# A change to a kernel

A Trainium2 kernel in raw Bass. Each change is traced through the code before it is run; then its result is given, and at the end why.

## The inputs

From the reference program:

~~~python
D_MODEL = 1024
BATCH = 1
SEQ = 512
DEPTH = 1
DEC_BATCH = 1
DEC_SEQ = 1024
PAST_LEN = 128
MIX_DIM = D_MODEL
POOL_WINDOWS = (2, 4, 8, 16)
N_POOL_GROUPS = len(POOL_WINDOWS)
POOL_DIM = MIX_DIM // 2
POOL_GROUP_DIM = POOL_DIM // N_POOL_GROUPS
N_HEADS = 8
QK_NOPE_DIM = 64
QK_ROPE_DIM = 32
V_HEAD_DIM = 64
ATTN_DIM = N_HEADS * V_HEAD_DIM
Q_LORA_RANK = 384
KV_LORA_RANK = 256
ROPE_THETA = 10000.0
Q_BLOCK = 128
IN_PROJ_DIM = POOL_DIM + Q_LORA_RANK + KV_LORA_RANK + QK_ROPE_DIM
N_EXPERTS = 16
CAPACITY_FACTOR = 2
FFN_HIDDEN = 512
LN_EPS = 1e-5
RMS_EPS = 1e-6
DEEPNORM_ALPHA = (2.0 * DEPTH) ** 0.25
DEEPNORM_BETA = (8.0 * DEPTH) ** -0.25
kernel_name = "hybrid_pool_mla_expert_choice_encoder"
_drawn_inputs = setup_inputs
def setup_inputs(seed: int = 0) -> dict:
    key = jax.random.key(seed)
    ks = jax.random.split(key, 24)
    f32 = jnp.float32
    L = DEPTH
    def nrm(k, shape, scale):
        return jax.random.normal(k, shape, f32) * scale
    return {
        "x_prompt": jax.random.normal(ks[0], (BATCH, SEQ, D_MODEL), f32),
        "x_sample": jax.random.normal(ks[1], (DEC_BATCH, DEC_SEQ, D_MODEL), f32),
        "ln_in_g": 1.0 + nrm(ks[2], (D_MODEL,), 0.02),
        "ln_in_b": nrm(ks[3], (D_MODEL,), 0.02),
        "w_in": nrm(ks[4], (L, D_MODEL, IN_PROJ_DIM), D_MODEL ** -0.5),
        "w_pool": nrm(ks[5], (L, N_POOL_GROUPS, POOL_GROUP_DIM, POOL_GROUP_DIM), POOL_GROUP_DIM ** -0.5),
        "pool_scale": 1.0 + nrm(ks[6], (L, POOL_DIM), 0.1),
        "q_norm_g": 1.0 + nrm(ks[7], (L, Q_LORA_RANK), 0.02),
        "w_uq": nrm(ks[8], (L, Q_LORA_RANK, N_HEADS * (QK_NOPE_DIM + QK_ROPE_DIM)), Q_LORA_RANK ** -0.5),
        "kv_norm_g": 1.0 + nrm(ks[9], (L, KV_LORA_RANK), 0.02),
        "w_ukv": nrm(ks[10], (L, KV_LORA_RANK, N_HEADS * (QK_NOPE_DIM + V_HEAD_DIM)), KV_LORA_RANK ** -0.5),
        "w_o": nrm(ks[11], (L, MIX_DIM, D_MODEL), MIX_DIM ** -0.5 * DEEPNORM_BETA),
        "ln1_g": 1.0 + nrm(ks[12], (L, D_MODEL), 0.02),
        "ln1_b": nrm(ks[13], (L, D_MODEL), 0.02),
        "w_router": nrm(ks[14], (L, D_MODEL, N_EXPERTS), D_MODEL ** -0.5),
        "w_gate": nrm(ks[15], (L, N_EXPERTS, D_MODEL, FFN_HIDDEN), D_MODEL ** -0.5),
        "w_up": nrm(ks[16], (L, N_EXPERTS, D_MODEL, FFN_HIDDEN), D_MODEL ** -0.5),
        "w_down": nrm(ks[17], (L, N_EXPERTS, FFN_HIDDEN, D_MODEL), FFN_HIDDEN ** -0.5 * DEEPNORM_BETA),
        "ln2_g": 1.0 + nrm(ks[18], (L, D_MODEL), 0.02),
        "ln2_b": nrm(ks[19], (L, D_MODEL), 0.02),
    }
def setup_inputs(seed=0):
    import zlib
    import numpy as np
    out = dict(_drawn_inputs(seed))
    spreads = {}
    factors = {'ln_in_b': 2.879,
     'q_norm_g': 8.0,
     'kv_norm_g': 8.0,
     'ln2_g': 24.351,
     'ln2_b': 23.88,
     'pool_scale': 4.472,
     'ln1_g': 2.677,
     'ln1_b': 3.73}
    for name, (base, spread) in spreads.items():
        noise = np.random.default_rng([zlib.crc32(name.encode()), seed]).standard_normal(out[name].shape)
        drawn = base * np.exp(spread * noise) if base else spread * noise
        out[name] = __import__('jax').numpy.asarray(drawn.astype(out[name].dtype))
    for name, factor in factors.items():
        out[name] = (out[name] * factor).astype(out[name].dtype)
    return out
~~~

## The kernel

This version passes the check below. Parts that the changes do not touch are left out, as marked.

~~~python
from contextlib import ExitStack
import concourse.bass as bass
from concourse import mybir
import numpy as np
F32, F32R, U32, I32 = mybir.dt.float32, mybir.dt.float32r, mybir.dt.uint32, mybir.dt.int32
ALU, ACT, AX = mybir.AluOpType, mybir.ActivationFunctionType, mybir.AxisListType
P = 128
D = 1024
S_SAMPLE, S_PROMPT = 1024, 512
T = S_SAMPLE + S_PROMPT
N_TILES = T // P
SAMPLE_TILES = S_SAMPLE // P
POOL_WINDOWS = (2, 4, 8, 16)
POOL_DIM, GROUP = 512, 128
N_HEADS, NOPE, ROPE, V_DIM = 8, 64, 32, 64
QK = NOPE + ROPE
Q_RANK, KV_RANK = 384, 256
# ... lines 18 to 22 left out
SCALE = 1.0 / float(np.sqrt(QK))
KD = D // P
QT_, KVT_ = Q_RANK // P, KV_RANK // P
# ... lines 26 to 28 left out
    def sb(self, name, shape, dt=F32):
        return self.ctx.enter_context(self.nc.sbuf_tensor(name, shape, dt))
    def ps(self, name, shape=(P, 512)):
        return self.ctx.enter_context(self.nc.psum_tensor(name, list(shape), F32))
    def sem(self, name):
        self.sems.append(self.ctx.enter_context(self.nc.semaphore(name)))
        return self.sems[-1]
# ... lines 36 to 45 left out
def three_passes(nc, out, a_hi, a_lo, b_hi, b_lo, first, last):
    nc.tensor.matmul(out, a_hi, b_hi, start=first, stop=False)
    nc.tensor.matmul(out, a_hi, b_lo, start=False, stop=False)
    return nc.tensor.matmul(out, a_lo, b_hi, start=False, stop=last)
def wait_carrier(nc, cell):
    nc.vector.memset(cell[:, :], 0.0)
def f32(ap):
    return ap.bitcast(F32)
def phase_project(nc, ident, dram):
    with ExitStack() as ctx:
        m = Scope(nc, ctx)
        x_in = m.sb("x_in", [P, 2, D])
        x0 = m.sb("x0", [P, 2, D])
# ... lines 59 to 61 left out
        RING = 5
# ... lines 63 to 71 left out
        mean_sq, rms = m.sb("lat_mean_sq", [P, 2, 2]), m.sb("lat_rms", [P, 2, 2])
        lat = m.sb("lat_scaled", [P, 2, Q_RANK + KV_RANK])
# ... lines 74 to 85 stand in the diff
        ps_qr, ps_kv = m.ps("ps_latT_q_rope"), m.ps("ps_latT_kv")
        x_loaded = [m.sem(f"a_x_loaded{s}") for s in range(2)]
        consts_loaded, ln_loaded = m.sem("a_consts_loaded"), m.sem("a_ln_loaded")
        w_loaded = [m.sem(f"a_w_loaded{s}") for s in range(RING)]
# ... lines 90 to 95 left out
        lat_done, sq_done, rms_eps, rms_done = m.sem("a_lat_done"), m.sem("a_sq_done"), m.sem("a_rms_eps"), m.sem("a_rms_done")
# ... lines 97 to 104 stand in the diff
        N_BLOCKS = N_TILES // 2
        PAIRS = N_BLOCKS // 2
# ... lines 107 to 111 left out
        def _(sp):
            def load_x(rows, s):
                sp.dma_start(x_in[:, s, :], rows).then_inc(x_loaded[s], 16)
# ... lines 115 to 139 left out
            def step(i, rows_of_tile, last=False):
                for b in range(2):
# ... lines 142 to 146 left out
                    for s in range(2):
                        sp.wait_ge(x0_done, 2 * j + s + 1)
                        sp.dma_start(dram["x0"][bass.ds((2 * j + s) * P, P), :], x0[:, s, :]).then_inc(x0_stored[s], 16)
# ... lines 150 to 163 stand in the diff
                step(i, rows_known, last=i == PAIRS - 1)
# ... lines 165 to 172 stand in the diff
            pool.memset(eps[:, 0:1], LN_EPS).then_inc(filled, 1)
            pool.memset(eps[:, 1:3], RMS_EPS).then_inc(filled, 1)
            pool.memset(k_rope[:, :, :], 0.0).then_inc(filled, 1)
            def reciprocal_std(j, s):
                pool.wait_ge(stats_done, 2 * j + s + 1)
                pool.tensor_tensor(rstd[:, s:s + 1], moments[:, s, 1:2], eps[:, 0:1], ALU.add).then_inc(eps_added, 1)
# ... lines 179 to 210 left out
        def _(act):
# ... lines 212 to 233 left out
            def copy_u(j, h):
                act.wait_ge(u_done, 2 * j + h + 1)
                act.wait_ge(u_stored, 16 * j)
                act.activation(uT[:, 2 * h:2 * h + 2, :], ps_u[h][:, :].rearrange("p (g t) -> p g t", g=2),
# ... lines 238 to 250 stand in the diff
                    for s in range(2):
# ... lines 252 to 262 left out
        def _(dve):
# ... lines 264 to 282 left out
            def rest_x0T(j, s, slot):
                for h in range(2):
                    dve.wait_ge(tr_hi_done, 2 * (2 * j + s) + h + 1)
                    hi = x0T_hi[slot][:, 4 * h:4 * h + 4, s * P:(s + 1) * P]
# ... lines 287 to 289 left out
            def scale_latents(j, s, position):
# ... lines 291 to 298 left out
                sin = rope_sin[:, bass.ds(position, 1), :].rearrange("p a c -> p (a c)")
                nc.vector.tensor_tensor(kr_cos[:, s, :], raw, cos, ALU.mult).then_inc(kr_products, 1)
# ... lines 301 to 307 stand in the diff
                    nc.vector.tensor_tensor(both[:, :, h * half:(h + 1) * half], a, b, ALU.add).then_inc(lat_scaled, 1)
# ... lines 309 to 323 stand in the diff
            dve.wait_ge(ln_loaded, 32)
            for s in range(2):
                normalise(0, s)
            for c in range(KD + KVT_):
                dve.wait_ge(w_hi_done, c + 1)
                if c < KD:
                    nc.vector.tensor_tensor(w_lo[:, c, :], w_raw[:, c % RING, :], f32(w_hi[:, c, :]),
                                            ALU.subtract).then_inc(w_lo_done, 1)
# ... lines 332 to 337 left out
            def step(i, positions, last=False):
                for b in range(2):
# ... lines 340 to 348 left out
                    for s in range(2):
                        if s:
                            scale_latents(j, 1, positions + 2 * b + 1)
# ... lines 352 to 357 stand in the diff
        @block.tensor
        def _(pe):
# ... lines 360 to 369 left out
            def latents(j, s, slot):
                t = 2 * j + s
                pe.wait_ge(tr_lo_done, 4 * j + 2 * s + 2)
                pe.wait_ge(lat_scaled, 4 * t)
# ... lines 374 to 380 stand in the diff
                        a_hi, a_lo = (x[slot][:, k, s * P:(s + 1) * P] for x in (x0T_hi, x0T_lo))
                        last = three_passes(nc, ps_lat[h][:, 0:c1 - c0], a_hi, a_lo,
# ... lines 383 to 393 left out
            def transpose_latents(j, s):
# ... lines 395 to 401 stand in the diff
                nc.tensor.transpose(ps_qr[:, Q_RANK:Q_RANK + P], k_rope[:, s, :], ident[:, :])
                for k in range(KVT_):
# ... lines 404 to 406 left out
            def values(j, s):
                if isinstance(j, int) or s == 0:
# ... lines 409 to 415 stand in the diff
                transpose_x0(0, s)
# ... lines 417 to 438 left out
def phase_attention(nc, ident, dram):
    with ExitStack() as ctx:
        m = Scope(nc, ctx)
        BLK = 512
        PAIRS, BLOCKS, UNITS = N_HEADS // 2, 6, 12
        steps = [(b, [t]) if b % 3 < 2 else (b, [2 * t, 2 * t + 1])
                 for b in range(BLOCKS) for t in range(4 if b % 3 < 2 else 2)]
        STEPS, HALVES = len(steps), 2 * len(steps)
# ... lines 447 to 453 stand in the diff
        def output_parts(n):
            return [(u, part) for u in range(UNITS) for part in range(2 if u in SPLIT else 1) if last_step[u] + 2 + part == n]
# ... lines 456 to 462 left out
        def half_place(n, h):
            k, x = (0, h) if is_prompt(n) else (4 * h, steps[n][1][0] % 2)
            return slice(None), slice(k, k + 4), slice(x * P, (x + 1) * P)
        qn_hi, qn_lo = m.sb("qn_hi", [P, QT_, T], F32R), m.sb("qn_lo", [P, QT_, T], F32R)
# ... lines 467 to 475 stand in the diff
        neg_max = m.sb("neg_max", [P, 2, 2])
        row_sum, inv_sum = m.sb("row_sum", [P, 4]), m.sb("inv_sum", [P, 2, N_TILES])
# ... lines 478 to 486 left out
        inv_count = m.sb("inv_count", [P, S_SAMPLE])
        ps_s = [m.ps(f"ps_scores{s}", (P, 1024)) for s in range(2)]
# ... lines 489 to 504 stand in the diff
            m.sem("b_" + x) for x in ("o_done", "inv_done", "o_low_copied", "o_added"))
        inv_stored = [m.sem(f"b_inv_stored{h}") for h in range(2)]
# ... lines 507 to 529 stand in the diff
        block = ctx.enter_context(nc.Block())
        @block.sync
        def _(sp):
# ... lines 533 to 568 stand in the diff
                        with nc.allow_non_contiguous_dma("a float per row, once a head"):
                            sp.dma_start(of_head.rearrange("h (t p) -> p (h t)", p=P), inv_sum[:, head, :]).then_inc(inv_stored[head], 16)
# ... lines 571 to 577 left out
        def _(pool):
# ... lines 579 to 581 left out
            for start, n in ((0, S_SAMPLE), (S_SAMPLE, S_PROMPT)):
# ... lines 583 to 587 left out
                for g, window in enumerate(POOL_WINDOWS):
# ... lines 589 to 595 left out
                    src, dst, other = u_in, sum_a, sum_b
                    pool.tensor_tensor(dst[:, 1:width], u_in[:, 0:width - 1], u_in[:, 1:width], ALU.add).then_inc(window_step, 1)
                    steps += 1
                    reach, size = 1, 2
                    while size < window:
                        src, dst, other = dst, other, dst
                        half = size // 2
                        lo, hi = reach + half, width - (reach - 1) - half
# ... lines 604 to 606 left out
                        reach, size = lo, 2 * size
# ... lines 608 to 614 left out
                    pool.dma_start(dram["dT"][g * GROUP:(g + 1) * GROUP, start:start + n], dst[:, body]).then_inc(d_stored, 16)
            pool.wait_ge(d_stored, 16 * loads)
        @block.scalar
        def _(act):
            def round_weights(i):
                act.wait_ge(wk_loaded, 32 * (i + 1))
                act.wait_ge(k_done, 3 * i)
                act.activation(wk_hi[:, :, :], wk_raw[:, :, :, :].rearrange("p t h c -> p t (h c)"), ACT.Copy).then_inc(w_hi_done, 1)
                act.wait_ge(wq_widened, 4 * (i + 1))
# ... lines 624 to 640 stand in the diff
            def round_probsT(i, n):
                unit = unit_of[n]
                for h in range(2):
                    act.wait_ge(o_done, UNITS * i + max(unit - 1, 0))
                    act.wait_ge(t_done, HALVES * i + 2 * n + h + 1)
                    act.activation(pT_hi[unit % 2][half_place(n, h)], ps_t[h][:, :].rearrange("p (k t) -> p k t", t=P),
                                   ACT.Copy).then_inc(t_hi_done, 1)
# ... lines 648 to 656 left out
            def copy_low(i, unit):
                act.wait_ge(o_done, UNITS * i + unit + 1)
                act.wait_ge(o_added, UNITS * i + unit)
                act.activation(o_low[:, :], ps_o[V_DIM:P, 0:2 * P], ACT.Copy).then_inc(o_low_copied, 1)
            def round_keys(i, blocks=range(3)):
                for blk in blocks:
                    act.wait_ge(k_done, 3 * i + blk + 1)
# ... lines 664 to 673 stand in the diff
                        copy_low(i, unit)
                    if n:
                        round_probsT(i, n - 1)
                    ahead = next_block(i, n, last)
                    in_block = n - first_step[steps[n][0]]
# ... lines 679 to 690 stand in the diff
                round_probsT(i, STEPS - 1)
                if not last:
                    round_keys(i + 1, (0, 1))
                copy_low(i, UNITS - 2)
# ... lines 695 to 705 stand in the diff
        @block.vector
        def _(dve):
            def widen_weights(i):
                dve.wait_ge(wq_loaded, 16 * (i + 1))
                dve.wait_ge(w_lo_done, 2 * i)
                half = ROPE // 2
                for dst, src, size in ((0, NOPE, ROPE), (ROPE, NOPE + half, half), (ROPE + half, NOPE, half), (2 * ROPE, 0, NOPE)):
                    nc.vector.tensor_copy(wq_wide[:, :, :, dst:dst + size], wq_raw[:, :, :, src:src + size]).then_inc(wq_widened, 1)
            def rest_weights(i):
                dve.wait_ge(w_hi_done, 2 * i + 1)
                nc.vector.tensor_tensor(wk_lo[:, :, :], wk_raw[:, :, :, :].rearrange("p t h c -> p t (h c)"),
                                        f32(wk_hi[:, :, :]), ALU.subtract).then_inc(w_lo_done, 1)
                dve.wait_ge(w_hi_done, 2 * i + 2)
                nc.vector.tensor_tensor(wq_lo[:, :, :, :], wq_wide[:, :, :, :], f32(wq_hi[:, :, :, :]),
# ... lines 720 to 739 stand in the diff
            def maximum(i, n):
# ... lines 741 to 745 left out
            def rest_probsT(i, n):
                unit, tiles = unit_of[n], slice(steps[n][1][0], steps[n][1][-1] + 1)
# ... lines 748 to 751 left out
                for h in range(2):
                    dve.wait_ge(t_hi_done, HALVES * i + 2 * n + h + 1)
                    at = half_place(n, h)
                    nc.vector.tensor_tensor(pT_lo[unit % 2][at], ps_t[h][:, :].rearrange("p (k t) -> p k t", t=P),
                                            f32(pT_hi[unit % 2][at]), ALU.subtract).then_inc(t_lo_done, 1)
            def divide(i, unit):
                b = unit // 2
                dve.wait_ge(o_low_copied, UNITS * i + unit + 1)
                dve.wait_ge(o_stored[b % 2], 16 * (3 * i + b // 2))
                nc.vector.tensor_tensor(o_out[:, b % 2, o_cols(unit)], ps_o[0:V_DIM, 0:2 * P], o_low[:, :], ALU.add).then_inc(o_added, 1)
            def rest_keys(i, blocks=range(3)):
                for blk in blocks:
                    for head in range(2):
                        dve.wait_ge(k_hi_done, 6 * i + 2 * blk + 2)
# ... lines 766 to 790 stand in the diff
                    if ahead and in_block == 0:
# ... lines 792 to 799 stand in the diff
                        rest_weights(i + 1)
                divide(i, UNITS - 3)
# ... lines 802 to 813 left out
        def _(pe):
            def key_block(i, blk):
                if blk == 0:
                    pe.wait_ge(w_lo_done, 2 * i + 2)
                for k in range(KVT_):
                    cols = slice(blk * BLK, (blk + 1) * BLK)
                    last = three_passes(nc, ps_k[blk], wk_hi[:, k, :], wk_lo[:, k, :], kvn_hi[:, k, cols], kvn_lo[:, k, cols],
                                        k == 0, k == KVT_ - 1)
                last.then_inc(k_done, 1)
            def query_block(i, b):
                head, blk = b // 3, b % 3
                if b == 0:
# ... lines 826 to 831 stand in the diff
                                        qn_hi[:, k, cols], qn_lo[:, k, cols], k == 0, k == QT_ - 1)
                last.then_inc(q_done, 1)
# ... lines 834 to 840 stand in the diff
                    t, key = (tiles[x], S_SAMPLE) if is_prompt(n) else (tiles[0], x * BLK)
                    rows, cols = slice(t * P, (t + 1) * P), slice(key, key + BLK)
# ... lines 843 to 845 left out
            def transpose_probs(i, n):
                for h in range(2):
                    pe.wait_ge(exp_done, STEPS * i + n + 1)
                    pe.wait_ge(t_lo_done, HALVES * i + max(2 * n + h - 1, 0))
                    for k in range(4):
                        last = nc.tensor.transpose(ps_t[h][:, k * P:(k + 1) * P],
                                                   probs[:, n % 2, (4 * h + k) * P:(4 * h + k + 1) * P], ident[:, :])
                    last.then_inc(t_done, 1)
# ... lines 854 to 861 stand in the diff
                for k in range(part * nk // parts, (part + 1) * nk // parts):
                    both = v_parts[:, start // P + k, head, :, :].rearrange("p a v -> p (a v)")
                    nc.tensor.matmul(ps_o[:, 0:2 * P], both, pT_hi[unit % 2][:, k, :], start=k == 0, stop=False)
# ... lines 865 to 883 stand in the diff
                        outputs(i, unit, part)
# ... lines 885 to 895 left out
class ExpertWeights:
    CHUNK, HALF, N_CHUNKS = 2048, FFN // 2, 6
# ... lines 898 to 900 left out
        self.dram = dram
        self.raw = m.sb("w_raw", [P, self.N_CHUNKS, self.CHUNK])
        self.hi = [m.sb(f"w_hi{c}", [P, self.CHUNK], F32R) for c in range(self.EARLY)]
        self.lo = [m.sb(f"w_lo{c}", [P, self.CHUNK], F32R) for c in range(self.EARLY)]
        self.loaded = [m.sem(f"expert_loaded{c}") for c in range(self.N_CHUNKS)]
        self.hi_done, self.lo_done = m.sem("expert_hi_done"), m.sem("expert_lo_done")
    def load(self, sp, e, c):
        if c in self.DOWN:
            rows = slice((c - 4) * 2 * P, (c - 3) * 2 * P)
            src = self.dram["w_down"][bass.ds(e, 1), rows, :].rearrange("e (k p) d -> p (e k) d", p=P)
            dst = self.raw[:, c, :].rearrange("p (k d) -> p k d", d=D)
        else:
            w = self.dram["w_gate" if c in self.GATE else "w_up"]
            cols = slice(c // 2 * self.HALF, (c // 2 + 1) * self.HALF)
            src = w[bass.ds(e, 1), :, cols].rearrange("e (k p) f -> p (e k) f", p=P)
            dst = self.raw[:, c, :].rearrange("p (k f) -> p k f", f=self.HALF)
        sp.dma_start(dst, src).then_inc(self.loaded[c], 16)
def phase_mix(nc, ident, dram, route, experts):
    with ExitStack() as ctx:
# ... lines 920 to 927 left out
        x0, x1, acc = m.sb("x0_again", [P, 2, D]), m.sb("x1", [P, 2, D]), m.sb("acc_out", [P, 2, D])
# ... lines 929 to 935 left out
        SAMPLE_ROWS, PROMPT_ROWS, ROWS = slice(0, N_EXPERTS), slice(32, 32 + N_EXPERTS), 32 + N_EXPERTS
# ... lines 937 to 965 left out
        JOIN = sum(a + b for a, b in EARLY_TOPK.values())
# ... lines 967 to 1296 left out
        self.nc, self.dram = nc, dram
        rows = experts.raw[:, :, :].rearrange("p c (h d) -> p (c h) d", d=D)
# ... lines 1299 to 1303 left out
        self.loaded, self.stored = [m.sem(f"e_loaded{b}") for b in range(self.SLOTS)], [m.sem(f"e_stored{b}") for b in range(self.SLOTS)]
# ... lines 1305 to 1314 left out
        def step(i, dst, first_row, last=False):
# ... lines 1316 to 1337 left out
        def step(i, last=False):
# ... lines 1339 to 1373 left out
        def step(i, last=False):
# ... lines 1375 to 1387 left out
def phase_experts(nc, ident, dram, route, experts):
    with ExitStack() as ctx:
        m = Scope(nc, ctx)
        CS, CP = CAP_SAMPLE, CAP_PROMPT
        N = CS + CP
        FT = FFN // P
        CHUNK, HALF, N_CHUNKS = experts.CHUNK, experts.HALF, experts.N_CHUNKS
        GATE, UP, DOWN = experts.GATE, experts.UP, experts.DOWN
        raw, loaded = experts.raw, experts.loaded
# ... lines 1397 to 1683 left out
def constants():
    inv = (1.0 / (np.float32(10000.0) ** (np.arange(0, ROPE, 2, dtype=np.float32) / np.float32(ROPE)))).astype(np.float32)
# ... lines 1686 to 1688 left out
    q_table = np.concatenate([cos, cos, -sin, sin, np.ones((S_SAMPLE, NOPE))], axis=1).T * SCALE
# ... lines 1690 to 1701 left out
INPUTS = {
# ... lines 1703 to 1706 left out
    "w_gate": (N_EXPERTS, D, FFN), "w_up": (N_EXPERTS, D, FFN), "w_down": (N_EXPERTS, FFN, D),
# ... lines 1708 to 1714 stand in the diff
    dram = {}
    for name, shape in INPUTS.items():
        dram[name] = nc.dram_tensor("in_" + name, shape, F32, kind="ExternalInput").ap()
    for name, a in constants().items():
        dram[name] = nc.dram_tensor("in_" + name, a.shape, F32, kind="ExternalInput").ap()
    for name, shape in SCRATCH.items():
        dram[name] = nc.dram_tensor("scratch_" + name, shape, F32).ap()
    dram["y_prompt"] = nc.dram_tensor("y_prompt", (S_PROMPT, D), F32, kind="ExternalOutput").ap()
    dram["y_sample"] = nc.dram_tensor("y_sample", (S_SAMPLE, D), F32, kind="ExternalOutput").ap()
    with ExitStack() as ctx:
# ... lines 1725 to 1727 left out
        with nc.Block() as block:
            @block.gpsimd
            def _(pool):
# ... lines 1731 to 1755 left out
~~~

## The check

Each version is built for the chip and then run in the instruction-level simulator with its race detector on. The run must end, and the outputs must be finite and agree with the reference within bounds. A version can fail by a data race, a semaphore race, a deadlock, NaN or inf, wrong values, a read of memory that it has not written, or a refusal by the build. The simulator fills memory that was never written with NaN and refuses most reads of bytes that still belong to an earlier tile.

## Change 1, to the kernel above

~~~diff
--- before.py
+++ after.py
@@ -74,12 +74,14 @@
         rope_cos, rope_sin = m.sb("rope_cos", [P, SAMPLE_TILES, ROPE]), m.sb("rope_sin", [P, SAMPLE_TILES, ROPE])
         kr_cos, kr_sin = m.sb("kr_cos", [P, 2, ROPE]), m.sb("kr_sin", [P, 2, ROPE])
         k_rope = m.sb("k_rope_twice", [P, 2, P])
+        KR = 2 * ROPE
         q_g, kv_g = m.sb("q_norm_gain", [P, QT_]), m.sb("kv_norm_gain", [P, KVT_])
         qT, kvT = m.sb("qT", [P, QT_, 2 * P]), m.sb("kvT", [P, KVT_, 2 * P])
-        kvT_hi, kvT_lo = m.sb("kvT_hi", [P, 2, KVT_, P], F32R), m.sb("kvT_lo", [P, 2, KVT_, P], F32R)
-        krT = m.sb("krT", [P, 2 * P])
+        qT_hi, qT_lo = m.sb("qT_hi", [P, QT_, 2 * P], F32R), m.sb("qT_lo", [P, QT_, 2 * P], F32R)
+        kvT_hi, kvT_lo = m.sb("kvT_hi", [P, KVT_, 2 * P], F32R), m.sb("kvT_lo", [P, KVT_, 2 * P], F32R)
+        krT_hi, krT_lo = m.sb("krT_hi", [KR, 2 * P], F32R), m.sb("krT_lo", [KR, 2 * P], F32R)
         uT = m.sb("uT", [P, 4, 2 * P])
-        v_out = m.sb("v_out", [P, 2, 512])
+        v_out = m.sb("v_out", [P, 2, N_HEADS, 2, V_DIM], F32R)
         ps_tr = [m.ps(f"ps_transpose{b}") for b in range(2)]
         ps_lat = [m.ps(f"ps_lat{b}") for b in range(2)]
         ps_u = [m.ps(f"ps_u{b}") for b in range(2)]
@@ -97,8 +99,9 @@
         lat_scaled, kr_products = m.sem("a_lat_scaled"), m.sem("a_kr_products")
         u_done, u_copied, u_stored = m.sem("a_u_done"), m.sem("a_u_copied"), m.sem("a_u_stored")
         latT_done, latT_scaled = m.sem("a_latT_done"), m.sem("a_latT_scaled")
-        kr_copied, kv_hi_done, kv_lo_done = m.sem("a_kr_copied"), m.sem("a_kv_hi_done"), m.sem("a_kv_lo_done")
-        v_done, v_copied = m.sem("a_v_done"), m.sem("a_v_copied")
+        kv_hi_done, kv_lo_done = m.sem("a_kv_hi_done"), m.sem("a_kv_lo_done")
+        kr_hi_done, kr_lo_done, q_hi_done, q_lo_done = (m.sem("a_" + x) for x in ("kr_hi_done", "kr_lo_done", "q_hi_done", "q_lo_done"))
+        v_done, v_hi_done, v_lo_done = m.sem("a_v_done"), m.sem("a_v_hi_done"), m.sem("a_v_lo_done")
         v_stored = [m.sem(f"a_v_stored{s}") for s in range(2)]
         q_stored, kv_stored, kr_stored = m.sem("a_q_stored"), m.sem("a_kv_stored"), m.sem("a_kr_stored")
         filled = m.sem("a_filled")
@@ -150,14 +153,18 @@
                     cols = bass.ds(j * 2 * P, 2 * P)
                     sp.wait_ge(u_copied, 2 * j + 2)
                     sp.dma_start(dram["uT"].rearrange("(g p) t -> p g t", p=P)[:, :, cols], uT[:, :, :]).then_inc(u_stored, 16)
-                    sp.wait_ge(latT_scaled, 4 * j + 4)
-                    sp.dma_start(dram["qT"].rearrange("(g p) t -> p g t", p=P)[:, :, cols], qT[:, :, :]).then_inc(q_stored, 16)
-                    sp.dma_start(dram["kvT"].rearrange("(g p) t -> p g t", p=P)[:, :, cols], kvT[:, :, :]).then_inc(kv_stored, 16)
-                    sp.wait_ge(kr_copied, 2 * j + 2)
-                    sp.dma_start(dram["krT"][:, cols], krT[:, :]).then_inc(kr_stored, 16)
+                    sp.wait_ge(kv_lo_done, 2 * j + 2)
+                    sp.wait_ge(kr_lo_done, 2 * j + 2)
+                    for part, kv, kr in (("hi", kvT_hi, krT_hi), ("lo", kvT_lo, krT_lo)):
+                        sp.dma_start(dram["kvT_" + part].rearrange("(g p) t -> p g t", p=P)[:, :, cols], f32(kv[:, :, :])).then_inc(kv_stored, 16)
+                        sp.dma_start(dram["krT_" + part][:, cols], f32(kr[:, :])).then_inc(kr_stored, 16)
+                    sp.wait_ge(q_lo_done, 2 * j + 2)
+                    for part, q in (("hi", qT_hi), ("lo", qT_lo)):
+                        sp.dma_start(dram["qT_" + part].rearrange("(g p) t -> p g t", p=P)[:, :, cols], f32(q[:, :, :])).then_inc(q_stored, 16)
                     for s in range(2):
-                        sp.wait_ge(v_copied, 2 * j + s + 1)
-                        sp.dma_start(dram["v"][bass.ds((2 * j + s) * P, P), :], v_out[:, s, :]).then_inc(v_stored[s], 16)
+                        sp.wait_ge(v_lo_done, 2 * j + s + 1)
+                        sp.dma_start(dram["v"][bass.ds((2 * j + s) * P, P), :],
+                                     f32(v_out[:, s, :, :, :].rearrange("p h a v -> p (h a v)"))).then_inc(v_stored[s], 16)
             with sp.Fori(0, PAIRS - 2) as i:
                 step(i, lambda t: dram["x_sample"][bass.ds(t * P, P), :])
             for i in range(PAIRS - 2, PAIRS):
@@ -165,8 +172,9 @@
             for s in range(2):
                 sp.wait_ge(x0_stored[s], 16 * N_BLOCKS)
                 sp.wait_ge(v_stored[s], 16 * N_BLOCKS)
-            for sem in (u_stored, q_stored, kv_stored, kr_stored):
-                sp.wait_ge(sem, 16 * N_BLOCKS)
+            sp.wait_ge(u_stored, 16 * N_BLOCKS)
+            for sem in (q_stored, kv_stored, kr_stored):
+                sp.wait_ge(sem, 32 * N_BLOCKS)
         @block.gpsimd
         def _(pool):
             pool.memset(half_neg[:, :], -0.5).then_inc(filled, 1)
@@ -238,13 +246,17 @@
                                ACT.Copy).then_inc(u_copied, 1)
             def copy_latT(j, s):
                 act.wait_ge(latT_scaled, 2 * (2 * j + s) + 2)
-                act.activation(kvT_hi[:, s, :, :], kvT[:, :, s * P:(s + 1) * P], ACT.Copy).then_inc(kv_hi_done, 1)
-                act.wait_ge(kr_stored, 16 * j)
-                act.activation(krT[:, s * P:(s + 1) * P], ps_qr[:, Q_RANK:Q_RANK + P], ACT.Copy).then_inc(kr_copied, 1)
+                cols = slice(s * P, (s + 1) * P)
+                act.wait_ge(kv_stored, 32 * j)
+                act.activation(kvT_hi[:, :, cols], kvT[:, :, cols], ACT.Copy).then_inc(kv_hi_done, 1)
+                act.wait_ge(kr_stored, 32 * j)
+                act.activation(krT_hi[:, cols], ps_qr[0:KR, Q_RANK:Q_RANK + P], ACT.Copy).then_inc(kr_hi_done, 1)
+                act.wait_ge(q_stored, 32 * j)
+                act.activation(qT_hi[:, :, cols], qT[:, :, cols], ACT.Copy).then_inc(q_hi_done, 1)
             def copy_v(j, s):
                 act.wait_ge(v_done, 2 * j + s + 1)
                 act.wait_ge(v_stored[s], 16 * j)
-                act.activation(v_out[:, s, :], ps_lat[s][:, :], ACT.Copy).then_inc(v_copied, 1)
+                act.activation(v_out[:, s, :, 0, :], ps_lat[s][:, :].rearrange("p (h v) -> p h v", v=V_DIM), ACT.Copy).then_inc(v_hi_done, 1)
             def step(i, last=False):
                 for b in range(2):
                     j = 2 * i + b
@@ -301,7 +313,7 @@
                 nc.vector.tensor_tensor(kr_sin[:, s, :], raw, sin, ALU.mult).then_inc(kr_products, 1)
                 dve.wait_ge(kr_products, 2 * t + 2)
                 half = ROPE // 2
-                both = k_rope[:, s, :].rearrange("p (d c) -> p d c", d=2)
+                both = k_rope[:, s, 0:KR].rearrange("p (d c) -> p d c", d=2)
                 for h in range(2):
                     a = kr_cos[:, s:s + 1, h * half:(h + 1) * half].to_broadcast([P, 2, half])
                     b = kr_sin[:, s:s + 1, (1 - h) * half:(2 - h) * half].to_broadcast([P, 2, half])
@@ -309,15 +321,24 @@
             def scale_latT(j, s):
                 t = 2 * j + s
                 dve.wait_ge(latT_done, t + 1)
-                dve.wait_ge(q_stored, 16 * j)
-                dve.wait_ge(kv_stored, 16 * j)
+                dve.wait_ge(q_lo_done, t - s)
                 nc.vector.tensor_tensor(qT[:, :, s * P:(s + 1) * P], ps_qr[:, 0:Q_RANK].rearrange("p (k t) -> p k t", t=P),
                                         q_g[:, :].unsqueeze(2).to_broadcast([P, QT_, P]), ALU.mult).then_inc(latT_scaled, 1)
                 nc.vector.tensor_tensor(kvT[:, :, s * P:(s + 1) * P], ps_kv[:, 0:KV_RANK].rearrange("p (k t) -> p k t", t=P),
                                         kv_g[:, :].unsqueeze(2).to_broadcast([P, KVT_, P]), ALU.mult).then_inc(latT_scaled, 1)
                 dve.wait_ge(kv_hi_done, t + 1)
-                nc.vector.tensor_tensor(kvT_lo[:, s, :, :], kvT[:, :, s * P:(s + 1) * P], f32(kvT_hi[:, s, :, :]),
-                                        ALU.subtract).then_inc(kv_lo_done, 1)
+                cols = slice(s * P, (s + 1) * P)
+                nc.vector.tensor_tensor(kvT_lo[:, :, cols], kvT[:, :, cols], f32(kvT_hi[:, :, cols]), ALU.subtract).then_inc(kv_lo_done, 1)
+                dve.wait_ge(kr_hi_done, t + 1)
+                nc.vector.tensor_tensor(krT_lo[:, cols], ps_qr[0:KR, Q_RANK:Q_RANK + P], f32(krT_hi[:, cols]), ALU.subtract).then_inc(kr_lo_done, 1)
+            def rest_qT(j, s):
+                cols = slice(s * P, (s + 1) * P)
+                dve.wait_ge(q_hi_done, 2 * j + s + 1)
+                nc.vector.tensor_tensor(qT_lo[:, :, cols], qT[:, :, cols], f32(qT_hi[:, :, cols]), ALU.subtract).then_inc(q_lo_done, 1)
+            def rest_v(j, s):
+                dve.wait_ge(v_hi_done, 2 * j + s + 1)
+                nc.vector.tensor_tensor(v_out[:, s, :, 1, :], ps_lat[s][:, :].rearrange("p (h v) -> p h v", v=V_DIM),
+                                        f32(v_out[:, s, :, 0, :]), ALU.subtract).then_inc(v_lo_done, 1)
             for s in range(2):
                 statistics(0, s)
             dve.wait_ge(filled, 4)
@@ -352,6 +373,9 @@
                         scale_latT(j, s)
                         if more:
                             rest_x0T(j + 1, s, 1 - b)
+                        rest_qT(j, s)
+                    for s in range(2):
+                        rest_v(j, s)
             with dve.Fori(0, PAIRS - 1) as i:
                 step(i, 4 * i)
             step(PAIRS - 1, 0, last=True)
@@ -374,7 +398,7 @@
                 pe.wait_ge(kr_products, 2 * t)
                 for h, (c0, c1) in enumerate(((POOL_DIM, POOL_DIM + SPLIT), (POOL_DIM + SPLIT, IN_DIM))):
                     if s == 0 and not (isinstance(j, int) and j == 0):
-                        pe.wait_ge(v_copied, 2 * j - 1 + h)
+                        pe.wait_ge(v_lo_done, 2 * j - 1 + h)
                     for k in range(KD):
                         if isinstance(t, int) and t == 0 and h == 0:
                             pe.wait_ge(w_lo_done, k + 1)
@@ -395,7 +419,7 @@
                 t = 2 * j + s
                 pe.wait_ge(lat_scaled, 4 * t + 4)
                 if not (isinstance(t, int) and t == 0):
-                    pe.wait_ge(kr_copied, t)
+                    pe.wait_ge(kr_lo_done, t)
                     pe.wait_ge(latT_scaled, 2 * t)
                 for k in range(QT_):
                     nc.tensor.transpose(ps_qr[:, k * P:(k + 1) * P], lat[:, s, k * P:(k + 1) * P], ident[:, :])
@@ -409,7 +433,7 @@
                     pe.wait_ge(w_lo_done, KD + KVT_)
                 pe.wait_ge(kv_lo_done, 2 * j + s + 1)
                 for k in range(KVT_):
-                    last = three_passes(nc, ps_lat[s][:, :], kvT_hi[:, s, k, :], kvT_lo[:, s, k, :],
+                    last = three_passes(nc, ps_lat[s][:, :], kvT_hi[:, k, s * P:(s + 1) * P], kvT_lo[:, k, s * P:(s + 1) * P],
                                         wv_hi[:, k, :], wv_lo[:, k, :], k == 0, k == KVT_ - 1)
                 last.then_inc(v_done, 1)
             for s in range(2):
@@ -447,7 +471,6 @@
         first_step = [[b for b, _ in steps].index(b) for b in range(BLOCKS)]
         unit_of = [2 * b + tiles[0] // 2 for b, tiles in steps]
         last_step = [max(n for n in range(STEPS) if unit_of[n] == u) for u in range(UNITS)]
-        V_STEP = 2
         def is_prompt(n):
             return steps[n][0] % 3 == 2
         SPLIT = (0, 1, 2, 6, 7, 8)
@@ -467,9 +490,8 @@
         kvn_hi, kvn_lo = m.sb("kvn_hi", [P, KVT_, T], F32R), m.sb("kvn_lo", [P, KVT_, T], F32R)
         k_hi, k_lo = m.sb("k_hi", [P, 2, T], F32R), m.sb("k_lo", [P, 2, T], F32R)
         q_hi, q_lo = m.sb("q_hi", [P, 2, BLK], F32R), m.sb("q_lo", [P, 2, BLK], F32R)
-        q_table, q_work, q_moved = m.sb("q_table", [P, S_SAMPLE]), m.sb("q_work", [P, BLK]), m.sb("q_moved", [ROPE, BLK])
+        q_table, q_work = m.sb("q_table", [P, S_SAMPLE]), m.sb("q_work", [P, BLK])
         v_parts = m.sb("v_hi_lo", [P, N_TILES, 2, 2, V_DIM], F32R)
-        v_raw = m.sb("v_raw", [P, N_TILES, 2, V_DIM])
         probs = m.sb("probs", [P, 2, S_SAMPLE])
         pT_hi = [m.sb(f"pT_hi{s}", [P, 8, 2 * P], F32R) for s in range(2)]
         pT_lo = [m.sb(f"pT_lo{s}", [P, 8, 2 * P], F32R) for s in range(2)]
@@ -489,16 +511,14 @@
         ps_t = [m.ps(f"ps_probsT{s}") for s in range(2)]
         ps_k = [ps_s[0][:, 0:BLK], ps_s[0][:, BLK:2 * BLK], ps_s[1][:, 0:BLK]]
         ps_q, ps_o = m.ps("ps_q"), m.ps("ps_o")
-        RING = 6
-        lat_loaded = [m.sem(f"b_lat_loaded{s}") for s in range(RING)]
-        lat_hi_done, lat_lo_done = m.sem("b_lat_hi_done"), m.sem("b_lat_lo_done")
+        kv_loaded, q_loaded = [m.sem(f"b_kv_loaded{x}") for x in range(3)], [m.sem(f"b_q_loaded{x}") for x in range(3)]
+        kr_loaded, kr_rest_loaded = m.sem("b_kr_loaded"), m.sem("b_kr_rest_loaded")
         table_loaded = m.sem("b_table_loaded")
-        wq_loaded, wk_loaded, v_loaded = m.sem("b_wq_loaded"), m.sem("b_wk_loaded"), m.sem("b_v_loaded")
+        wq_loaded, wk_loaded, v_loaded = m.sem("b_wq_loaded"), m.sem("b_wk_loaded"), [m.sem(f"b_v_loaded{h}") for h in range(2)]
         wq_widened, w_hi_done, w_lo_done = m.sem("b_wq_widened"), m.sem("b_w_hi_done"), m.sem("b_w_lo_done")
-        v_hi_done, v_lo_done = m.sem("b_v_hi_done"), m.sem("b_v_lo_done")
         k_done, k_hi_done, k_lo_done = m.sem("b_k_done"), m.sem("b_k_hi_done"), m.sem("b_k_lo_done")
-        q_done, q_rotated, q_shifted = m.sem("b_q_done"), m.sem("b_q_rotated"), m.sem("b_q_shifted")
-        q_added, q_hi_done, q_lo_done = m.sem("b_q_added"), m.sem("b_q_hi_done"), m.sem("b_q_lo_done")
+        q_done, q_rotated = m.sem("b_q_done"), m.sem("b_q_rotated")
+        q_hi_done, q_lo_done = m.sem("b_q_hi_done"), m.sem("b_q_lo_done")
         s_done, max_done, exp_done = m.sem("b_s_done"), m.sem("b_max_done"), m.sem("b_exp_done")
         t_done, t_hi_done, t_lo_done = m.sem("b_t_done"), m.sem("b_t_hi_done"), m.sem("b_t_lo_done")
         o_done, inv_done, o_low_copied, o_added = (
@@ -507,23 +527,6 @@
         o_stored = [m.sem(f"b_o_stored{s}") for s in range(2)]
         u_loaded, count_loaded = m.sem("b_u_loaded"), m.sem("b_count_loaded")
         window_step, d_stored = m.sem("b_window_step"), m.sem("b_d_stored")
-        PIECE = T // 2
-        piece_raw = m.sb("piece_raw", [P, RING - 2, PIECE])
-        pieces = [("kvT", kvn_hi, kvn_lo, k, c) for k in range(KVT_) for c in range(2)] \
-            + [("krT", k_hi, k_lo, None, c) for c in range(2)] \
-            + [("qT", qn_hi, qn_lo, k, c) for c in range(2) for k in range(QT_)]
-        FIRST_QUERY_PIECES = 2 * KVT_ + 2 + QT_
-        def raw_piece(n, rows=P):
-            slot = n % RING
-            return probs[0:rows, slot, 0:PIECE] if slot < 2 else piece_raw[0:rows, slot - 2, :]
-        def piece_views(n, part):
-            _, hi, lo, k, c = pieces[n]
-            buf = hi if part == "hi" else lo
-            cols = slice(c * PIECE, (c + 1) * PIECE)
-            if k is not None:
-                return [(buf[:, k, cols], raw_piece(n), f32(hi[:, k, cols]))]
-            return [(buf[0:2 * ROPE, h, cols], raw_piece(n, 2 * ROPE), f32(hi[0:2 * ROPE, h, cols])) for h in range(2)]
-        splits_before = [sum(2 if pieces[x][3] is None else 1 for x in range(n)) for n in range(len(pieces) + 1)]
         def next_block(i, n, last):
             b = steps[n][0] + 1
             return (i, b) if b < BLOCKS else None if last else (i + 1, 0)
@@ -533,36 +536,48 @@
             w_q = dram["w_uq"].rearrange("(t p) (h c) -> p t (h c)", p=P, c=QK)
             w_k = dram["w_ukv"].rearrange("(t p) (h c) -> t p h c", p=P, c=NOPE + V_DIM)
             v_rows = dram["v"].rearrange("(t p) c -> p t c", p=P)
-            def load_v(v_column):
-                sp.dma_start(v_raw[:, :, :, :].rearrange("p t h v -> p t (h v)"), v_rows[:, :, bass.ds(v_column, 2 * V_DIM)]).then_inc(v_loaded, 16)
+            def load_v(column, head):
+                sp.dma_start(f32(v_parts[:, :, head, :, :].rearrange("p t a v -> p t (a v)")),
+                             v_rows[:, :, bass.ds(column, 2 * V_DIM)]).then_inc(v_loaded[head], 16)
             def load_weights(q_column, head):
                 sp.dma_start(wq_raw[:, :, :, :].rearrange("p t h c -> p t (h c)"),
                              w_q[:, :, bass.ds(q_column, 2 * QK)]).then_inc(wq_loaded, 16)
                 for k in range(KVT_):
                     sp.dma_start(wk_raw[:, k, :, :], w_k[k][:, bass.ds(head, 2), 0:NOPE]).then_inc(wk_loaded, 16)
+            def load_latents(name, hi, lo, blk, loaded):
+                cols = slice(blk * BLK, (blk + 1) * BLK)
+                for part, to in (("hi", hi), ("lo", lo)):
+                    sp.dma_start(f32(to[:, :, cols]), dram[name + part].rearrange("(k p) t -> p k t", p=P)[:, :, cols]).then_inc(loaded[blk], 16)
+            def load_rotary(head, cols, loaded):
+                for part, to in (("hi", k_hi), ("lo", k_lo)):
+                    sp.dma_start(f32(to[0:2 * ROPE, head, cols]), dram["krT_" + part][:, cols]).then_inc(loaded, 16)
             load_weights(0, 0)
-            for n, (name, _, _, k, c) in enumerate(pieces):
-                if n >= RING:
-                    sp.wait_ge(lat_lo_done, splits_before[n - RING + 1])
-                cols = slice(c * PIECE, (c + 1) * PIECE)
-                rows, n_rows = (slice(k * P, (k + 1) * P), P) if k is not None else (slice(0, 2 * ROPE), 2 * ROPE)
-                sp.dma_start(raw_piece(n, n_rows), dram[name][rows, cols]).then_inc(lat_loaded[n % RING], 16)
-                if n == FIRST_QUERY_PIECES - 1:
-                    sp.dma_start(q_table[:, :], dram["q_table"]).then_inc(table_loaded, 16)
-                    load_v(0)
+            load_latents("kvT_", kvn_hi, kvn_lo, 0, kv_loaded)
+            load_latents("kvT_", kvn_hi, kvn_lo, 1, kv_loaded)
+            load_latents("qT_", qn_hi, qn_lo, 0, q_loaded)
+            sp.dma_start(q_table[:, :], dram["q_table"]).then_inc(table_loaded, 16)
+            load_rotary(0, slice(0, S_SAMPLE), kr_loaded)
+            load_latents("kvT_", kvn_hi, kvn_lo, 2, kv_loaded)
+            load_latents("qT_", qn_hi, qn_lo, 1, q_loaded)
+            load_v(0, 0)
+            load_rotary(0, slice(S_SAMPLE, T), kr_rest_loaded)
+            load_latents("qT_", qn_hi, qn_lo, 2, q_loaded)
+            load_rotary(1, slice(0, T), kr_rest_loaded)
+            load_v(2 * V_DIM, 1)
             def step(i, last=False):
                 if not last:
-                    at = [sp.snap((i + 1) * 2 * size) for size in (QK, 1, V_DIM)]
-                    sp.wait_ge(v_lo_done, i + 1)
+                    at = [sp.snap((i + 1) * 2 * size) for size in (QK, 1)]
                     sp.wait_ge(w_lo_done, 2 * i + 2)
-                    load_weights(*at[0:2])
-                    load_v(at[2])
+                    load_weights(*at)
                 for b in range(BLOCKS):
                     head, blk = b // 3, b % 3
                     first = POOL_DIM + (2 * i + head) * V_DIM
                     rows = bass.ds(first if last else sp.snap(first), V_DIM)
                     sp.wait_ge(o_added, UNITS * i + 2 * b + 2)
                     sp.dma_start(dram["mixT"][rows, blk * BLK:(blk + 1) * BLK], o_out[:, b % 2, :]).then_inc(o_stored[b % 2], 16)
+                    if blk == 2 and not last:
+                        sp.wait_ge(o_done, UNITS * i + 2 * b + 2)
+                        load_v(sp.snap((2 * i + 2 + head) * 2 * V_DIM), head)
                     if blk == 2:
                         sp.wait_ge(inv_done, STEPS * i + last_step[2 * b + 1] + 1)
                         of_head = dram["inv"][bass.ds(2 * i + head if last else sp.snap(2 * i + head), 1), :]
@@ -624,17 +639,8 @@
                 act.wait_ge(q_done, BLOCKS * i)
                 act.activation(wq_hi[:, :, :, :], wq_wide[:, :, :, :], ACT.Copy).then_inc(w_hi_done, 1)
             round_weights(0)
-            def round_pieces(first, after):
-                for n in range(first, after):
-                    act.wait_ge(lat_loaded[n % RING], 16 * (n // RING + 1))
-                    for out, src, _ in piece_views(n, "hi"):
-                        act.activation(out, src, ACT.Copy).then_inc(lat_hi_done, 1)
-            def shift_rope(i, b):
+            def round_q(i, b):
                 act.wait_ge(q_rotated, BLOCKS * i + b + 1)
-                act.wait_ge(q_added, BLOCKS * i + b)
-                act.activation(q_moved[:, :], q_work[ROPE:2 * ROPE, :], ACT.Copy).then_inc(q_shifted, 1)
-            def round_q(i, b):
-                act.wait_ge(q_added, BLOCKS * i + b + 1)
                 if b != 0 or not isinstance(i, int) or i > 0:
                     act.wait_ge(s_done, STEPS * i + (first_step[b - 1] if b else first_step[-1] - STEPS))
                 act.activation(q_hi[:, b % 2, :], q_work[:, :], ACT.Copy).then_inc(q_hi_done, 1)
@@ -664,10 +670,6 @@
                     for head in range(2):
                         act.activation(k_hi[NOPE:P, head, blk * BLK:(blk + 1) * BLK],
                                        ps_k[blk][head * NOPE:(head + 1) * NOPE, :], ACT.Copy).then_inc(k_hi_done, 1)
-            def round_v(i):
-                act.wait_ge(v_loaded, 16 * (i + 1))
-                act.wait_ge(o_done, UNITS * i)
-                act.activation(v_parts[:, :, :, 0, :], v_raw[:, :, :, :], ACT.Copy).then_inc(v_hi_done, 1)
             def step(i, last=False):
                 for n in range(STEPS):
                     for unit in finished_at(n):
@@ -679,12 +681,8 @@
                     if ahead and in_block == 1 and is_prompt(n):
                         round_q(*ahead)
                     exponent(i, n)
-                    if ahead and in_block == 0:
-                        shift_rope(*ahead)
                     if ahead and in_block == 1 and not is_prompt(n):
                         round_q(*ahead)
-                    if n == V_STEP:
-                        round_v(i)
                     if n == first_step[4] + 1 and not last:
                         round_weights(i + 1)
                 copy_low(i, UNITS - 3)
@@ -695,11 +693,9 @@
                 if not last:
                     round_keys(i + 1, (2,))
                 copy_low(i, UNITS - 1)
-            round_pieces(0, FIRST_QUERY_PIECES)
-            round_keys(0)
-            shift_rope(0, 0)
+            round_keys(0, (0, 1))
             round_q(0, 0)
-            round_pieces(FIRST_QUERY_PIECES, len(pieces))
+            round_keys(0, (2,))
             with act.Fori(0, PAIRS - 1) as i:
                 step(i)
             step(PAIRS - 1, last=True)
@@ -720,20 +716,12 @@
                                         ALU.subtract).then_inc(w_lo_done, 1)
             widen_weights(0)
             rest_weights(0)
-            def rest_pieces(first, after):
-                for n in range(first, after):
-                    for x, (out, src, hi) in enumerate(piece_views(n, "lo")):
-                        dve.wait_ge(lat_hi_done, splits_before[n] + x + 1)
-                        nc.vector.tensor_tensor(out, src, hi, ALU.subtract).then_inc(lat_lo_done, 1)
             def rotate(i, b):
                 blk = b % 3
                 dve.wait_ge(q_done, BLOCKS * i + b + 1)
                 dve.wait_ge(q_lo_done, BLOCKS * i + b)
                 position = 0 if blk == 2 else blk * BLK
                 nc.vector.tensor_tensor(q_work[:, :], ps_q[:, :], q_table[:, position:position + BLK], ALU.mult).then_inc(q_rotated, 1)
-            def add_rope(i, b):
-                dve.wait_ge(q_shifted, BLOCKS * i + b + 1)
-                nc.vector.tensor_tensor(q_work[0:ROPE, :], q_work[0:ROPE, :], q_moved[:, :], ALU.add).then_inc(q_added, 1)
             def rest_q(i, b):
                 dve.wait_ge(q_hi_done, BLOCKS * i + b + 1)
                 nc.vector.tensor_tensor(q_lo[:, b % 2, :], q_work[:, :], f32(q_hi[:, b % 2, :]), ALU.subtract).then_inc(q_lo_done, 1)
@@ -766,25 +754,17 @@
                         keep = (slice(NOPE, P), head, slice(blk * BLK, (blk + 1) * BLK))
                         nc.vector.tensor_tensor(k_lo[keep], ps_k[blk][head * NOPE:(head + 1) * NOPE, :], f32(k_hi[keep]),
                                                 ALU.subtract).then_inc(k_lo_done, 1)
-            def rest_v(i):
-                dve.wait_ge(v_hi_done, i + 1)
-                nc.vector.tensor_tensor(v_parts[:, :, :, 1, :], v_raw[:, :, :, :], f32(v_parts[:, :, :, 0, :]),
-                                        ALU.subtract).then_inc(v_lo_done, 1)
-            rest_pieces(0, FIRST_QUERY_PIECES)
-            rest_keys(0)
+            rest_keys(0, (0, 1))
             dve.wait_ge(table_loaded, 16)
             rotate(0, 0)
-            add_rope(0, 0)
             rest_q(0, 0)
-            rest_pieces(FIRST_QUERY_PIECES, len(pieces))
+            rest_keys(0, (2,))
             def step(i, last=False):
                 for n in range(STEPS):
                     ahead = next_block(i, n, last)
                     in_block = n - first_step[steps[n][0]]
                     for unit in finished_at(n):
                         divide(i, unit)
-                    if ahead and in_block == 1:
-                        add_rope(*ahead)
                     maximum(i, n)
                     if n:
                         rest_probsT(i, n - 1)
@@ -792,8 +772,6 @@
                         rotate(*ahead)
                     if ahead and n < STEPS - 1 and in_block == (1 if is_prompt(n) else 2):
                         rest_q(*ahead)
-                    if n == V_STEP:
-                        rest_v(i)
                     if n == first_step[4] and not last:
                         widen_weights(i + 1)
                     if n == first_step[4] + 2 and not last:
@@ -826,6 +804,8 @@
                     pe.wait_ge(w_lo_done, 2 * i + 2)
                 if b or not isinstance(i, int) or i:
                     pe.wait_ge(q_rotated, BLOCKS * i + b)
+                if head == 0:
+                    pe.wait_ge(q_loaded[blk], 32)
                 for k in range(QT_):
                     cols = slice(blk * BLK, (blk + 1) * BLK)
                     last = three_passes(nc, ps_q[:, :], wq_hi[:, k, head, :], wq_lo[:, k, head, :],
@@ -834,7 +814,12 @@
             def scores(i, n):
                 b, tiles = steps[n]
                 if n == 0:
+                    pe.wait_ge(k_lo_done, 6 * i + 4)
+                    pe.wait_ge(kr_loaded, 32)
+                elif n == 1:
                     pe.wait_ge(k_lo_done, 6 * i + 6)
+                elif n == first_step[2]:
+                    pe.wait_ge(kr_rest_loaded, 64)
                 pe.wait_ge(q_lo_done, BLOCKS * i + b + 1)
                 pe.wait_ge(exp_done, STEPS * i + max(n - 1, 0))
                 for x in range(2):
@@ -854,8 +839,8 @@
             def outputs(i, unit, part=0):
                 head = unit // 6
                 start, nk = (S_SAMPLE, S_PROMPT // P) if is_prompt(last_step[unit]) else (0, S_SAMPLE // P)
-                if unit == 0:
-                    pe.wait_ge(v_lo_done, i + 1)
+                if unit % 6 == 0:
+                    pe.wait_ge(v_loaded[head], 16 * i + 16)
                 pe.wait_ge(t_lo_done, HALVES * i + 2 * last_step[unit] + 2)
                 pe.wait_ge(o_added, UNITS * i + unit)
                 parts = 2 if unit in SPLIT else 1
@@ -865,19 +850,18 @@
                     last = nc.tensor.matmul(ps_o[:, 0:2 * P], both, pT_lo[unit % 2][:, k, :], start=False, stop=k == nk - 1)
                 if part == parts - 1:
                     last.then_inc(o_done, 1)
-            pe.wait_ge(lat_lo_done, splits_before[2 * KVT_])
-            for blk in range(3):
+            for blk in range(2):
+                pe.wait_ge(kv_loaded[blk], 32)
                 key_block(0, blk)
-            pe.wait_ge(lat_lo_done, splits_before[FIRST_QUERY_PIECES])
             query_block(0, 0)
+            pe.wait_ge(kv_loaded[2], 32)
+            key_block(0, 2)
             def step(i, last=False):
                 for n in range(STEPS):
                     ahead = next_block(i, n, last)
                     scores(i, n)
                     if n:
                         transpose_probs(i, n - 1)
-                    else:
-                        pe.wait_ge(lat_lo_done, splits_before[-1])
                     if ahead and n == first_step[steps[n][0]]:
                         query_block(*ahead)
                     for unit, part in output_parts(n):
@@ -1708,7 +1692,9 @@
     "ln2_g": (D,), "ln2_b": (D,),
 }
 SCRATCH = {
-    "x0": (T, D), "uT": (POOL_DIM, T), "qT": (Q_RANK, T), "kvT": (KV_RANK, T), "krT": (P, T), "v": (T, 512), "inv": (N_HEADS, T), "dT": (POOL_DIM, T),
+    "qT_hi": (Q_RANK, T), "qT_lo": (Q_RANK, T), "kvT_hi": (KV_RANK, T), "kvT_lo": (KV_RANK, T),
+    "krT_hi": (2 * ROPE, T), "krT_lo": (2 * ROPE, T), "v": (T, N_HEADS * 2 * V_DIM),
+    "x0": (T, D), "uT": (POOL_DIM, T), "inv": (N_HEADS, T), "dT": (POOL_DIM, T),
     "mixT": (D, T), "x1": (T, D), "acc": (T, D),
 }
 def build(nc, phases="ABCD"):
~~~

### Trace

1. Hunks in order.
- Phase A buffers: `KR = 64`; `qT_hi/lo`, wider-indexed `kvT_hi/lo`, `krT_hi/lo` [64, 256], `v_out` [P, 2, 8, 2, 64] in F32R.
- Phase A semaphores: `kr_*`, `q_*`, `v_hi_done`, `v_lo_done`; `kr_copied` and `v_copied` go.
- SP stores: two parts for kv, kr and q; drain totals become 32 per block.
- ACT: `copy_latT`, `copy_v`. DVE: `k_rope` copies at 0:64, `scale_latT`, `rest_qT`, `rest_v` and their calls. PE: waits on `v_lo_done` and `kr_lo_done`, new kv indices.
- Phase B: `V_STEP`, `q_moved`, `v_raw`, the piece machinery, `shift_rope`, `add_rope`, `round_v` and `rest_v` go; DMAs fill the F32R buffers directly; keys are split (0, 1), then (2).
- PE: waits on `q_loaded`, `kv_loaded`, `kr_loaded`, `kr_rest_loaded`, `v_loaded`. `SCRATCH` gets new shapes.

2. Does the space hold in phase A? Growth per partition: q parts 2·3·256·4 = 6144 bytes; kv parts unchanged in size; kr 2048 against 1024; `v_out` 8192 against 4096. The growth is 11264 bytes. Weight and x0T declarations are left out, so the total cannot be formed. This stays a small risk. Phase B drops `v_raw` (6144), `piece_raw` (12288) and `q_moved`.

3. Is the rotary product still right without the addition? Before, `k_rope` with d=2 over 128 columns put copies at 0:32 and 64:96, with row block 32:64 zero after the transpose. Then `q_work[0:ROPE] += q_moved` was needed. Now `0:KR` puts copies at 0:32 and 32:64. Query rows 0:32 carry rope·cos; rows 32:64 carry the swapped halves times (-sin, sin). Both meet the same key values, so the matmul itself forms the sum. `k_hi[NOPE:P]` keeps rows 64:128 for the nope part. The algebra agrees.

4. `copy_latT` at j=0, s=0: ACT waits `latT_scaled` 2, `kv_stored` 0, writes kv hi, then kr hi from `ps_qr[0:64]`, then q hi. At j=3, s=1 it waits `latT_scaled` 16, `kv_stored` 96 and `q_stored` 96. Each block stores two DMAs of 16 on each semaphore, so 32·j is the full count for every earlier block. The Trainium skill warns that only the full DMA increment means that all data landed. These waits are full totals, and the final drain is 32·6 = 192.

5. Can a low part overwrite something still being stored? DVE waits `kv_hi_done` t+1, `kr_hi_done` t+1 or `q_hi_done` 2j+s+1 first. ACT issues each of those only after the matching stored wait, so the low writes inherit it. SP stores after `kv_lo_done`, `kr_lo_done` and `q_lo_done` reach 2j+2, which cover both halves and both parts.

6. Reuse of `qT`: DVE waits `q_lo_done, t - s`, that is 2j, both rest operations of the previous block. Each of those waited for its hi copy, so ACT has also finished. For `kvT`, the earlier rests stand before `rest_qT(j-1, 1)` in the strict DVE FIFO, whose completion is waited for.

7. Is bank `ps_qr` safe among three engines? ACT reads it after both scaling reads (`latT_scaled` 2t+2). DVE rereads it only after `kr_hi_done`. Its kv subtraction in between touches SBUF. The next PE transpose waits `kr_lo_done, t` and `latT_scaled, 2t`, so every reader is out.

8. `ps_lat` and v: PE finishes `values`, ACT writes `v_out[:, s, :, 0, :]`, DVE waits `v_hi_done` and writes slot 1 from the same bank. PE `latents(j, 0)` waits `v_lo_done, 2j-1+h`: at j=1, h=0 that is 1, h=1 it is 2. `rest_v(0,0)` and `rest_v(0,1)` give exactly these. SP stores only after `v_lo_done`; ACT reuses the slot after `v_stored[s]` 16·j. Eight heads · 2 · 64 is 1024 columns, the width of the new `v`.

9. Could the new `rest_v` at the end of a DVE block close a cycle? It needs `copy_v(j, s)`, which needs `values(j, s)`, which needs `kv_lo_done`, already issued in this DVE block. `rest_x0T(j+1, ...)` also stands before it. The ACT and PE step bodies that place those calls are left out; no printed line makes `copy_v(j)` depend on DVE's next block. The cycle is unproven rather than excluded by every line.

10. Phase B startup. `load_latents` increments `kv_loaded[blk]` twice, 32, and PE waits 32 for blocks 0, 1, then 2. `q_loaded[blk]` is waited for by head 0's block in `query_block`; head 1 follows it on PE. ACT does keys (0, 1), `round_q(0,0)`, keys 2. DVE does rests (0, 1), rotate, rest, rests 2. PE does keys 0, 1, query 0, key 2. These three orders match, so nobody waits backwards.

11. Does relaxing the wait in `scores` expose a bank? Step 0 writes `ps_s[0]` and reads keys 0 to 1023: it needs blocks 0 and 1, four increments, `6i + 4`. `ps_k[2]` lies in `ps_s[1]`, first reused by step 1, where the wait becomes `6i + 6`. Prompt keys start at `first_step[2]` = 8, later still.

12. Rotary loads: head 0, columns 0:1024, two DMAs, `kr_loaded` 32 before step 0. The rest is two more for head 0 and two for head 1, total 64, awaited at step 8. Head 1 starts at step 10. ACT key writes use partitions 64:128 and the DMA uses 0:64, so they are disjoint.

13. `q_work`: rotate waits `q_lo_done, 6i+b`; that rest followed `q_hi_done`, so both readers finished. `round_q` now waits `q_rotated`, the only writer. Rotation falls at in_block 0 and rounding at 1, also for two-step prompt blocks; the wrap block's final `rest_q` is in left-out lines that the diff leaves alone.

14. v reload: SP waits `o_done` at 12i+6 for head 0 and 12i+12 for head 1, the last readers of each half. It loads column (2i+2+head)·128. PE waits `v_loaded[head]` 16i+16 at units 0 and 6. At i=0 the initial columns are 0 and 128; at i=1, 256 and 384. The last trip reloads nothing.

15. Operand rules: the DMAs move float32 views on both sides, so no cast is asked of the SP queue. hi and lo bits were rounded by the F32R writes in phase A, and the views keep them. The Trainium skill does not say whether the build demands a rounding producer for F32R matmul inputs, which leaves a modest refusal risk. `v_parts` rows 0:128 come wholly from stored tiles, so no unwritten bytes are read.

16. Weighing: no printed line yields a fault. Remaining risks are phase A space, the F32R producer question and the unseen placement of `copy_v`. The riskiest new access is step 0's early write of `ps_s[0]` while key block 2 is still being drained; `pe.wait_ge(k_lo_done, 6 * i + 4)` together with the step 1 wait closes it. The forecast is a pass.

Verdict before the run: it passes the check (chance of passing: 80 in 100).

### Result

The version passed the check. It also gave the right result on a Trainium2 chip.

## Why change 1 passed

A near version failed with a data race:

~~~text
PsumBankConflict: PSUM bank conflict (core 0): PE WRITE(ps_scores1) and the earlier Activation READ(ps_scores1) both use PSUM bank 2, partitions 0-31, and nothing orders them: the earlier instruction is Activation instruction #126 and engine PE is only synchronized with Activation instructions through #125.
Prior Instruction I-2575 : ACT Activation wait:S[b_k_done]>=3 out=[dt.float32r@k_hi_set+197632:[[3072, 64], [1, 512]]] in=[dt.float32@ps_scores1_set:[[1024, 64], [1, 512]], 0, 1, 0] func=ActivationFunctionType.Copy  update:S[b_k_hi_done]++1
[cut]
~~~

From that version to this one:

~~~diff
--- before.py
+++ after.py
@@ -817,6 +817,7 @@
                     pe.wait_ge(k_lo_done, 6 * i + 4)
                     pe.wait_ge(kr_loaded, 32)
+                elif n == 1:
+                    pe.wait_ge(k_lo_done, 6 * i + 6)
                 elif n == first_step[2]:
-                    pe.wait_ge(k_lo_done, 6 * i + 6)
                     pe.wait_ge(kr_rest_loaded, 64)
                 pe.wait_ge(q_lo_done, BLOCKS * i + b + 1)
~~~

Most fragile is the split of the key work. Block 2's keys land in `ps_k[2]`, which is `ps_s[1][:, 0:BLK]`. They are rounded by `round_keys(0, (2,))` and `rest_keys(0, (2,))` after the first query block. Step 0 may start on `pe.wait_ge(k_lo_done, 6 * i + 4)`, since it needs key blocks 0 and 1 only. Step 1 has `pe.wait_ge(k_lo_done, 6 * i + 6)`: all six subtractions done, and each follows its ACT copy, so both readers have left the bank.

In the near version that wait stood at `first_step[2]`, step 8. Its message names a PE write of `ps_scores1` against ACT #126, a read waiting `b_k_done >= 3` and incrementing `b_k_hi_done`: block 2's copy. PE was synchronized only through #125, likely `round_q(0, 0)`, the ACT instruction before it. At step 1 the `exp_done` wait is 0 and orders nothing. That step 1 makes the write is likely, because the matmul lines are left out.

The deciding rule is the PSUM page's and the message's: accesses by two engines to one bank and quadrant must be ordered. The page adds that the chip does not arbitrate; it raises a collision error. The near version was not run on a chip. The passing version ran right on one.

The trace in hindsight. Step 11 decided it: four increments free step 0, and the `6i + 6` wait covers `ps_s[1]` before step 1. Recounted, these hold, as do the 11264 bytes of growth, the `kv_stored` totals 96 and 192, `first_step[2]` = 8, and columns 256 and 384. Step 9 rested on left-out placements of `copy_v` and `values`, step 13 on the left-out final `rest_q`, and step 11 took the target of the step 1 matmuls from unseen lines; the near message agrees with it. The result settles three doubts: phase A fits, the build accepts these F32R buffers filled by DMA from the scratch tensors through float32 views, and the new `rest_v` closes no cycle.

To carry over. When startup work is split so that the first step may begin early, list which PSUM tensors the remaining part still reads, and check that the first step writing each one waits for the last reader, not merely for the data it consumes.
